# A change to a kernel

A Trainium2 kernel in Tile. Each change is traced through the code before it is run; then its result is given, and at the end why.

## The inputs

From the reference program:

~~~python
D_MODEL = 1024
BATCH = 1
SEQ = 2048
DEPTH = 1
HEAD_DIM = 64
N_Q_HEADS = 8
N_KV_HEADS = 2
Q_PER_KV = N_Q_HEADS // N_KV_HEADS
ATTN_WIDTH = N_Q_HEADS * HEAD_DIM
KV_WIDTH = N_KV_HEADS * HEAD_DIM
WINDOW = 128
ATTN_BLOCK = 128
ROPE_THETA = 10000.0
SSM_HEADS = 8
SSM_HEAD_DIM = 64
SSM_WIDTH = SSM_HEADS * SSM_HEAD_DIM
SSM_GROUPS = 2
HEADS_PER_GROUP = SSM_HEADS // SSM_GROUPS
D_STATE = 128
CONV_WIDTH = 4
CHUNK = 128
CONV_CH = SSM_WIDTH + 2 * SSM_GROUPS * D_STATE
MIX_WIDTH = ATTN_WIDTH + SSM_WIDTH
IN_PROJ = ATTN_WIDTH + 2 * KV_WIDTH + SSM_WIDTH + CONV_CH + SSM_HEADS
D_FF = -(-8 * D_MODEL // (3 * 256)) * 256
N_MOD = 6
EPS = 1e-6
kernel_name = "hymba_swa_sink_ssd_adaln_layer"
~~~

The reference program's inputs, by name, type and shape:

~~~text
x: float32 [1, 2048, 1024]
c: float32 [1, 1024]
positions: int32 [1, 2048]
w_ada: float32 [1, 1024, 6144]
b_ada: float32 [1, 6144]
norm1_w: float32 [1, 1024]
w_in: float32 [1, 1024, 2312]
conv_w: float32 [1, 4, 1024]
conv_b: float32 [1, 1024]
dt_bias: float32 [1, 8]
a_log: float32 [1, 8]
d_skip: float32 [1, 8]
attn_sinks: float32 [1, 8]
ssm_norm_w: float32 [1, 512]
w_out: float32 [1, 1024, 1024]
norm2_w: float32 [1, 1024]
w_gate_up: float32 [1, 1024, 5632]
w_down: float32 [1, 2816, 1024]
final_norm_w: float32 [1024]
~~~

## The kernel

This version passes the check below. Parts that the changes do not touch are left out, as marked.

~~~python
import math
from contextlib import ExitStack, nullcontext
import numpy as np
import concourse.bass as bass
import concourse.tile as tile
from concourse import mybir
from concourse.masks import make_identity
from concourse._compat import with_exitstack
F32 = mybir.dt.float32
F32R = mybir.dt.float32r
I32 = mybir.dt.int32
AF = mybir.ActivationFunctionType
ALU = mybir.AluOpType
P = 128
S = 2048
D = 1024
KT = D // P
T = 512
NB = S // T
NT = T // P
FF = 2816
NF = FF // P
G = 4
EPS = 1e-6
NEG = -1e30
RAW, SPLIT = 5, 6
TMP, M1, M2, M4 = 8, 3, 8, 4
MIX, RATIO_UP = 1.1, 0.64
HALF = 32
ROPE_THETA = 10000.0
TWO_PI_1 = 6.25
TWO_PI_2 = float((np.float32(2 * math.pi - 6.25).view(np.int32) & np.int32(-4096)).view(np.float32))
TWO_PI_3 = float(np.float32(2 * math.pi - TWO_PI_1 - TWO_PI_2))
PI_IN = float(np.nextafter(np.float32(math.pi), np.float32(0)))
ROUND = 1.5 * 2.0 ** 23
@with_exitstack
def hymba_layer(ctx, tc, xT, crow, pos, wada, wadk, vecs, rows, wq, wkv, wz, wx, wo, wgu, wd4, wd2, outT):
    nc = tc.nc
    cst = ctx.enter_context(tc.tile_pool(name="cst", bufs=1))
    wt = ctx.enter_context(tc.tile_pool(name="wt", bufs=1))
    fw = ctx.enter_context(tc.tile_pool(name="fw", bufs=1))
    mixing, projecting, widening = ExitStack(), ExitStack(), ExitStack()
    sb = mixing.enter_context(tc.tile_pool(name="mix", bufs=1, side="right"))
    xp = widening.enter_context(tc.tile_pool(name="mxp", bufs=1))
    ip = projecting.enter_context(tc.tile_pool(name="inp", bufs=1, side="right"))
    pp = ctx.enter_context(tc.tile_pool(name="pp", bufs=1, space=bass.MemoryType.PSUM))
    dr = ctx.enter_context(tc.tile_pool(name="dr", bufs=1, space=bass.MemoryType.DRAM))
    def big(tag, bufs, dt=F32, pool=sb):
        return pool.tile([P, T], dt, name=tag, tag=tag, bufs=bufs)
    def pair(tag, bufs, dt=F32R, pool=sb):
        two = pool.tile([P, 2, T], dt, name=tag, tag=tag, bufs=bufs)
        return two[:, 0, :], two[:, 1, :]
    def bank(tag, bufs):
        return pp.tile([P, T], F32, name=tag, tag=tag, bufs=bufs)
    def dense():
        return bank("d", 4)
    def side_bank(i):
        return bank(("am", "at", "sm", "st")[i], 1)
    def tmp():
        return big("t", TMP, pool=fw)
    def sums(pool=fw):
        return big("acc", 1, pool=pool)
    class tiles:
        def __init__(self, pool, n1, n2, n4):
            self.pool, self.n1, self.n2, self.n4 = pool, n1, n2, n4
        def m1(self):
            return small([P, 2 * P], "m1", self.n1, pool=self.pool)
        def m2(self):
            return big("m2", self.n2, pool=self.pool)
        def m4(self):
            return self.pool.tile([P, 2, T], F32R, name="m4", tag="m4", bufs=self.n4)
    common, extra = tiles(sb, M1, M2, M4), tiles(xp, 3, 9, 4)
    def norm_bank():
        return dense()
    def small(shape, name, bufs=2, dt=F32, pool=sb):
        return pool.tile(shape, dt, name=name, tag=name, bufs=bufs)
    def const(shape, name, dt=F32, pool=sb):
        return pool.tile(shape, dt, name=name, tag=name, bufs=1)
    vec = const([P, 124], "vec", pool=cst)
    nc.sync.dma_start(vec, vecs)
    row = const([P, 32], "row")
    nc.sync.dma_start(row, rows.broadcast_to([P, 32]))
    posi = const([P, S // P], "posi", I32, pool=ip)
    nc.sync.dma_start(posi, pos)
    b_ada, n1w, n2w, fw_ = vec[:, 0:48], vec[:, 48:56], vec[:, 56:64], vec[:, 64:72]
    conv_w = vec[:, 72:104].rearrange("p (c i) -> p c i", i=4)
    conv_b, snw, ccol = vec[:, 104:112], vec[:, 112:116], vec[:, 116:124]
    dt_bias, a_log, d_skip, sinks = (row[:, i * 8:(i + 1) * 8] for i in range(4))
    ident = const([P, P], "ident", pool=cst)
    make_identity(nc, ident)
    ones = const([P, P], "ones", pool=cst)
    nc.gpsimd.memset(ones, 1.0)
    upper = const([P, P], "upper")
    nc.gpsimd.affine_select(out=upper, in_=ones, pattern=[[1, P]], compare_op=ALU.is_ge, fill=0.0,
                            base=0, channel_multiplier=-1)
    later_f = big("s", 3, pool=fw)[:, 0:P]
    nc.gpsimd.affine_select(out=later_f, in_=ones, pattern=[[-1, P]], compare_op=ALU.is_ge, fill=0.0,
                            base=-1, channel_multiplier=1)
    later_r = const([P, P], "later_r", F32R)
    nc.vector.tensor_copy(later_r, later_f)
    later = later_r.bitcast(F32)
    amask = const([P, 3 * P], "amask")
    nc.gpsimd.memset(amask, 0.0)
    for before in (amask[:, 0:P], amask[:, 2 * P:3 * P]):
        nc.gpsimd.affine_select(out=before, in_=before, pattern=[[1, P]], compare_op=ALU.is_ge, fill=NEG, base=-1,
                                channel_multiplier=-1)
    nc.gpsimd.affine_select(out=amask[:, P:2 * P], in_=amask[:, P:2 * P], pattern=[[-1, P]],
                            compare_op=ALU.is_ge, fill=NEG, base=0, channel_multiplier=1)
    halo = const([P, 8, 3], "halo", pool=ip)
    nc.gpsimd.memset(halo, 0.0)
    invf = const([P, HALF], "invf", pool=ip)
    freqs = np.float32(ROPE_THETA) ** (-np.arange(HALF, dtype=np.float32) / np.float32(HALF))
    for j in range(HALF):
        nc.gpsimd.memset(invf[:, j:j + 1], float(freqs[j]))
    csil = const([P, D], "csil", pool=ip)
    nc.sync.dma_start(csil, crow.broadcast_to([P, D]))
    def silu_c(i):
        cs, th = csil[:, i * T:(i + 1) * T], common.m2()
        nc.scalar.activation(th, cs, AF.Tanh, scale=0.5)
        nc.vector.scalar_tensor_tensor(cs, th, 1.0, cs, ALU.add, ALU.mult)
    def silu_columns():
        th = tmp()[:, 0:KT]
        nc.scalar.activation(th, ccol, AF.Tanh, scale=0.5)
        nc.vector.scalar_tensor_tensor(ccol, th, 1.0, ccol, ALU.add, ALU.mult)
    mod = const([P, 48], "mod", pool=cst)
    def ada(i, m):
        w = m().rearrange("p h t -> p (h t)").bitcast(F32)
        nc.sync.dma_start(w, wada[i])
        nc.vector.tensor_tensor_reduce(w, w, csil, 0.5, b_ada[:, i:i + 1], ALU.mult, ALU.add, mod[:, i:i + 1])
    def ada_loads(batch, ws):
        for w, src in zip(ws, wadk[batch]):
            nc.sync.dma_start(w.rearrange("p h t -> p (h t)"), src)
        return ws
    def ada_products(ws, out, ks):
        for k in ks:
            nc.tensor.matmul(out[0:1, :], ccol[:, k:k + 1], ws[k // 2][:, k % 2, :], start=k == 0, stop=k == KT - 1)
    def ada_columns(out, turned, d):
        line = tmp()[0:1, :]
        nc.scalar.copy(line, out[0:1, :])
        for j in range(4):
            nc.tensor.matmul(turned[:, 2 * j:2 * j + 2], line[:, j * P:(j + 1) * P], ones[0:1, 0:2], start=True, stop=True)
        got = turned[:, 0:8].rearrange("p (j k) -> p j k", k=2)[:, :, 0]
        for at, src in ((8 + d, got[:, 0:2]), (d, got[:, 2:4])):
            nc.vector.scalar_tensor_tensor(mod[:, at:at + 2], src, 0.5, b_ada[:, at:at + 2], ALU.mult, ALU.add)
        nc.vector.scalar_tensor_tensor(scl1[:, d:d + 2], mod[:, 8 + d:10 + d], 1.0, n1w[:, d:d + 2], ALU.add, ALU.mult)
    def ada_later(i):
        halves = [slice(0, T), slice(T, D)]
        ws = [big("aw", 2, pool=ip) for _ in halves]
        with tc.issue_after(last_fetched.ins):
            for w, hs in zip(ws, halves):
                nc.sync.dma_start(w, wada[i, :, hs])
        for _ in range(2):
            yield
        m, pt = mod[:, i:i + 1], small([P, 1], "part", 2, pool=ip)
        with tc.issue_after(first_done.ins):
            for w, hs, src, dst in zip(ws, halves, (b_ada[:, i:i + 1], pt), (pt, m)):
                nc.vector.tensor_tensor_reduce(w, w, csil[:, hs], 0.5, src, ALU.mult, ALU.add, dst)
        yield
    dsh = const([P, 4], "dsh", pool=cst)
    scl1 = const([P, 8], "scl1", pool=ip)
    scl2 = const([P, 8], "scl2", pool=cst)
    sh1, gate1, sh2, gate2 = (mod[:, i * 8:(i + 1) * 8] for i in (0, 2, 3, 5))
    cos = const([P, S // P, HALF], "cos", pool=ip)
    sin = const([P, S // P, HALF], "sin", pool=ip)
    posf = const([P, S // P], "posf", pool=ip)
    def rope_tables(lo, hi):
        n = (hi - lo) * HALF
        def work():
            return common.m2()[:, 0:n]
        ang = work()
        nc.vector.tensor_tensor(ang.rearrange("p (t j) -> p t j", j=HALF),
                                posf[:, lo:hi].unsqueeze(2).broadcast_to([P, hi - lo, HALF]),
                                invf.unsqueeze(1).broadcast_to([P, hi - lo, HALF]), ALU.mult)
        angles = []
        for dst, turn in ((sin, 0.0), (cos, 0.25)):
            k, r = work(), work()
            nc.vector.tensor_scalar(k, ang, 1.0 / (2 * math.pi), turn, ALU.mult, ALU.add)
            nc.vector.tensor_scalar(k, k, ROUND, None, ALU.add)
            nc.vector.tensor_scalar(k, k, ROUND, turn, ALU.subtract, ALU.subtract)
            nc.vector.scalar_tensor_tensor(r, k, -TWO_PI_1, ang, ALU.mult, ALU.add)
            nc.vector.scalar_tensor_tensor(r, k, -TWO_PI_2, r, ALU.mult, ALU.add)
            nc.vector.scalar_tensor_tensor(r, k, -TWO_PI_3, r, ALU.mult, ALU.add)
            rope_tables.last = nc.vector.tensor_scalar(r, r, PI_IN, -PI_IN, ALU.min, ALU.max)
            angles.append((dst, r))
        for dst, r in angles:
            nc.scalar.activation(dst[:, lo:hi, :].rearrange("p t j -> p (t j)"), r, AF.Sin)
    def rsqrt(y, ms, n, eng=nc.vector, tag="rsq", pool=cst):
        scr = small([P, 3, n], tag, 1, pool=pool)
        a, b, xh = (scr[:, i, :] for i in range(3))
        nc.vector.tensor_scalar(a.bitcast(I32), ms.bitcast(I32), 1, None, ALU.logical_shift_right)
        nc.vector.tensor_scalar(y.bitcast(I32), a.bitcast(I32), -1.0, float(0x5F3759DF), ALU.mult, ALU.add)
        if eng is nc.gpsimd:
            eng.tensor_scalar(xh, ms, -0.5, 0.0, ALU.mult, ALU.add)
            for _ in range(3):
                eng.tensor_tensor(a, y, y, ALU.mult)
                eng.tensor_tensor(b, a, xh, ALU.mult)
                eng.tensor_scalar(a, b, 1.0, 1.5, ALU.mult, ALU.add)
                eng.tensor_tensor(y, a, y, ALU.mult)
            return
        for _ in range(3):
            nc.vector.tensor_tensor(a, y, y, ALU.mult)
            nc.vector.scalar_tensor_tensor(b, a, -0.5, ms, ALU.mult, ALU.mult)
            nc.vector.scalar_tensor_tensor(y, b, 1.5, y, ALU.add, ALU.mult)
    def split(x, into):
        hi, lo = into
        nc.scalar.activation(hi, x, AF.Copy)
        split.last = nc.vector.tensor_tensor(lo, x, hi.bitcast(F32), ALU.subtract)
        return hi, lo
    split_d = {}
    def weight(src, n, key, store, eng=nc.gpsimd):
        two = wt.tile([P, 2, 528], F32R, name="w", tag="w", bufs=SPLIT)
        hi, lo = two[:, 0, :n], two[:, 1, :n]
        if key in split_d:
            nc.sync.dma_start(two[:, :, :n].bitcast(F32), split_d[key])
            return hi, lo
        raw = wt.tile([P, 528], F32, name="raw", tag="raw", bufs=RAW)
        nc.sync.dma_start(raw[:, :n], src)
        nc.scalar.activation(hi, raw[:, :n], AF.Copy)
        eng.tensor_tensor(lo, raw[:, :n], hi.bitcast(F32), ALU.subtract)
        if store:
            split_d[key] = dr.tile([P, 2, n], F32, name="w_" + "_".join(str(k) for k in key))
            nc.sync.dma_start(split_d[key], two[:, :, :n].bitcast(F32))
        return hi, lo
    def mm3(out, ahi, alo, bhi, blo, first, last):
        nc.tensor.matmul(out, ahi, bhi, start=first, stop=False)
        nc.tensor.matmul(out, ahi, blo, start=False, stop=False)
        mm3.last = nc.tensor.matmul(out, alo, bhi, start=False, stop=last)
    def square_into(acc, x, first, eng=nc.gpsimd, tmp=tmp):
        if first:
            nc.scalar.activation(acc, x, AF.Square)
        else:
            sq = tmp()[:, 0:x.shape[1]]
            nc.scalar.activation(sq, x, AF.Square)
            eng.tensor_tensor(acc, acc, sq, ALU.add)
    def rstd(acc, eng=nc.vector, st=None):
        st, n = norm_bank() if st is None else st, acc.shape[1] // P
        for t in range(n):
            nc.tensor.matmul(st[:, 2 * t:2 * t + 2], acc[:, t * P:(t + 1) * P], ones[:, 0:2], start=True, stop=True)
        return root_of(st, n, eng)
    def root_of(st, n, eng=nc.vector):
        ms = small([P, NT], "ms", 1, pool=cst)[:, 0:n]
        nc.vector.tensor_scalar(ms, st[:, 0:2 * n].rearrange("p (t k) -> p t k", k=2)[:, :, 0], 1.0 / D, EPS,
                                ALU.mult, ALU.add)
        y = small([P, NT], "rstd", 5, pool=cst)[:, 0:n]
        rsqrt(y, ms, n, eng)
        return y
    def quick_root(st, n, pool):
        scr = small([P, 4, NT], "qr", 2, pool=pool)
        ms, root, y, a = (scr[:, i, 0:n] for i in range(4))
        nc.vector.tensor_scalar(ms, st[:, 0:2 * n].rearrange("p (t k) -> p t k", k=2)[:, :, 0], 1.0 / D, EPS,
                                ALU.mult, ALU.add)
        nc.scalar.activation(root, ms, AF.Sqrt)
        nc.vector.reciprocal(y, root)
        nc.vector.tensor_tensor(a, y, y, ALU.mult)
        nc.vector.scalar_tensor_tensor(a, a, -0.5, ms, ALU.mult, ALU.mult)
        nc.vector.scalar_tensor_tensor(y, a, 1.5, y, ALU.add, ALU.mult)
        return y
    def spread(y, eng=nc.vector, bc=None):
        dg, n = tmp(), y.shape[1]
        for t in range(n):
            spread.last = eng.tensor_scalar(dg[:, t * P:(t + 1) * P], ident, y[:, t:t + 1], 0.0, ALU.mult, ALU.add)
        bc = (norm_bank() if bc is None else bc)[:, 0:n * P]
        nc.tensor.matmul(bc, ones, dg[:, 0:n * P], start=True, stop=True)
        return bc
    def modulated(x, bc, scale, shift, into):
        h = tmp()
        nc.vector.scalar_tensor_tensor(h, x, scale, bc, ALU.mult, ALU.mult)
        hi, lo = into
        nc.scalar.activation(hi, h, AF.Identity, bias=shift)
        modulated.last = nc.vector.scalar_tensor_tensor(lo, h, shift, hi.bitcast(F32), ALU.add, ALU.subtract)
        return hi, lo
    def load_x(b, d):
        x = tmp()
        load_x.last = nc.sync.dma_start(x, xT[b, d])
        return x
    def halved(two):
        return two[:, 0, :], two[:, 1, :]
    taken = [0]
    def operand():
        group = taken[0] // 4 % 3
        taken[0] += 1
        return pair(f"hl{group}", 4, pool=xp if group == 2 else ip)
    def norm1(b, h):
        acc = sums()
        for d in range(KT):
            square_into(acc, load_x(b, d), d == 0)
        yield
        y = rstd(acc)
        yield
        bc = big("bc", 1, pool=xp)
        nc.scalar.copy(bc, spread(y))
        yield
        for d in range(KT):
            h.append(modulated(load_x(b, d), bc, scl1[:, d:d + 1], sh1[:, d:d + 1], operand()))
        yield
    q_d = [dr.tile([P, T], F32, name=f"q{t}") for t in range(S // P)]
    z_d = [dr.tile([P, T], F32, name=f"z{t}") for t in range(S // P)]
    kv_d = [dr.tile([P, 2 * P], F32, name=f"kv{t}") for t in range(S // P)]
    xs_d = [dr.tile([8, P, T], F32, name=f"xs{b}") for b in range(NB)]
    dt_of = {}
    def staged():
        return small([P, 256], "so", 6, pool=ip)
    def rope(dst, src, heads, gt, eng=nc.gpsimd):
        s4 = src.rearrange("p (h two j) -> p h two j", two=2, j=HALF)
        d4 = dst.rearrange("p (h two j) -> p h two j", two=2, j=HALF)
        tm = big("s", 3, pool=fw)[:, :heads * 64]
        t4 = tm.rearrange("p (h two j) -> p h two j", two=2, j=HALF)
        c = cos[:, gt, :].unsqueeze(1).broadcast_to([P, heads, HALF])
        s = sin[:, gt, :].unsqueeze(1).broadcast_to([P, heads, HALF])
        for i in range(2):
            nc.vector.tensor_tensor(d4[:, :, i, :], s4[:, :, i, :], c, ALU.mult)
            nc.vector.tensor_tensor(t4[:, :, i, :], s4[:, :, 1 - i, :], s, ALU.mult)
        for i, op in ((0, ALU.subtract), (1, ALU.add)):
            eng.tensor_tensor(d4[:, :, i, :], d4[:, :, i, :], t4[:, :, i, :], op)
    def tokens(b, h, name, srcs, n, toks, bank_of=lambda i: dense()):
        per = 2 if n == 256 else 1
        banks = [bank_of(i) for i in range(len(toks) // per)]
        plan = [(i, t, banks[i // per][:, i % per * n:i % per * n + n]) for i, t in enumerate(toks)]
        for kp in range(KT // 2):
            whi, wlo = weight(srcs[kp], 2 * n, (name, kp), b == (0 if name[0] == "z" else 1) and toks[-1] == NT - 1)
            for e in range(2):
                k, cs = 2 * kp + e, slice(e * n, (e + 1) * n)
                for i, t, out in plan:
                    ts = slice(t * P, (t + 1) * P)
                    mm3(out, h[k][0][:, ts], h[k][1][:, ts], whi[:, cs], wlo[:, cs],
                        k == 0 and i % per == 0, k == KT - 1 and i % per == per - 1)
            if kp < KT // 2 - 1 and (per == 2 or kp % 2):
                yield
        return [(t, out) for _, t, out in plan]
    def queries(b, h):
        yield from two_parts(b, h, "q", wq, lambda part, t, ps: query(b, part, t, ps))
    def query(b, part, t, ps):
        q = staged()
        rope(q, ps, 4, b * NT + t)
        nc.sync.dma_start(q_d[b * NT + t][:, part * 256:part * 256 + 256], q)
    def two_parts(b, h, name, src, done):
        store, banks = b == (0 if name == "z" else 1), [None, None]
        for kh in range(2):
            for part in range(2):
                if kh == 0:
                    banks[part] = [dense(), dense()]
                outs = [banks[part][t // 2][:, t % 2 * 256:t % 2 * 256 + 256] for t in range(NT)]
                for kp in (2 * kh, 2 * kh + 1):
                    whi, wlo = weight(src[part][kp], 512, (f"{name}{part}", kp), store)
                    for e in range(2):
                        k, cs = 2 * kp + e, slice(e * 256, (e + 1) * 256)
                        for t, out in enumerate(outs):
                            ts = slice(t * P, (t + 1) * P)
                            mm3(out, h[k][0][:, ts], h[k][1][:, ts], whi[:, cs], wlo[:, cs],
                                k == 0 and t % 2 == 0, k == KT - 1 and t % 2 == 1)
                    if kp % 2 == 0:
                        yield
                if kh:
                    for t, out in enumerate(outs):
                        done(part, t, out)
                yield
    def first_columns(h):
        dt_of[0] = small([P, NT, 8], "dt", 3)
        qb, kb = [dense(), dense(), side_bank(2), side_bank(3)], [dense(), dense()]
        for k in range(KT):
            ws, e, ends = first_ws[k // 2], k % 2, (k == 0, k == KT - 1)
            cs, kvs = slice(e * 256, e * 256 + 256), slice(e * 264, e * 264 + 264)
            for t in range(NT):
                ts = slice(t * P, (t + 1) * P)
                for c in range(2):
                    mm3(qb[t][:, c * 256:c * 256 + 256], h[k][0][:, ts], h[k][1][:, ts], ws[c][0][:, cs], ws[c][1][:, cs],
                        ends[0] and c == 0, ends[1] and c == 1)
            for t in range(2):
                ts = slice(t * P, (t + 1) * P)
                mm3(kb[t][:, 0:264], h[k][0][:, ts], h[k][1][:, ts], ws[2][0][:, kvs], ws[2][1][:, kvs], *ends)
            yield
        for t, ps in enumerate(kb):
            key_value(0, t, ps, nc.vector)
        for t, ps in enumerate(qb):
            q = extra.m2()
            rope(q, ps, 8, t, nc.vector)
            nc.sync.dma_start(q_d[t], q)
    def key_value(b, t, ps, eng=nc.gpsimd):
        kv = staged()
        rope(kv[:, 0:P], ps[:, 0:P], 2, b * NT + t, eng)
        nc.scalar.copy(kv[:, P:2 * P], ps[:, P:2 * P])
        nc.vector.tensor_tensor(dt_of[b][:, t, :], ps[:, 2 * P:2 * P + 8], dt_bias, ALU.add)
        nc.sync.dma_start(kv_d[b * NT + t], kv)
    def keys_values(b, h, halves=(0, 1), bank_of=lambda i: dense()):
        if b and 0 in halves:
            dt_of[b] = small([P, NT, 8], "dt", 3)
        for half in halves:
            for t, ps in (yield from tokens(b, h, "kv", wkv, 264, (2 * half, 2 * half + 1), bank_of)):
                key_value(b, t, ps)
            yield
    def convolved(b, h):
        for c in range(8):
            ps = dense()
            for half in range(2):
                if half:
                    yield
                whi, wlo = weight(wx[c, half], T, ("x", c, half), b == 0, nc.gpsimd if half else nc.vector)
                for i in range(4):
                    k = 4 * half + i
                    ws = slice(i * P, (i + 1) * P)
                    mm3(ps, whi[:, ws], wlo[:, ws], h[k][0], h[k][1], k == 0, k == KT - 1)
            cin = small([P, T + 3], "cin", 2, pool=ip)
            nc.gpsimd.tensor_copy(cin[:, 0:3], halo[:, c, :])
            nc.scalar.copy(cin[:, 3:T + 3], ps)
            nc.gpsimd.tensor_copy(halo[:, c, :], cin[:, T:T + 3])
            cv, th, o = big("s", 3, pool=fw), big("s", 3, pool=fw), big("sx", 2, pool=ip)
            nc.scalar.activation(cv, cin[:, 0:T], AF.Identity, scale=conv_w[:, c, 0:1], bias=conv_b[:, c:c + 1])
            nc.scalar.activation(th, cin[:, 1:1 + T], AF.Copy, scale=conv_w[:, c, 1:2])
            nc.vector.scalar_tensor_tensor(cv, ps, conv_w[:, c, 3:4], cv, ALU.mult, ALU.add)
            nc.vector.scalar_tensor_tensor(th, cin[:, 2:2 + T], conv_w[:, c, 2:3], th, ALU.mult, ALU.add)
            nc.gpsimd.tensor_tensor(cv, cv, th, ALU.add)
            nc.scalar.activation(th, cv, AF.Tanh)
            nc.vector.scalar_tensor_tensor(o, th, 1.0, cv, ALU.add, ALU.mult)
            nc.sync.dma_start(xs_d[b][c], o)
            yield
    def gated(b, h):
        def gate(part, t, ps):
            z, th = staged(), big("s", 3, pool=fw)[:, 0:256]
            nc.scalar.activation(th, ps, AF.Tanh, scale=0.5)
            nc.vector.scalar_tensor_tensor(z, th, 1.0, ps, ALU.add, ALU.mult)
            nc.sync.dma_start(z_d[b * NT + t][:, part * 256:part * 256 + 256], z)
        yield from two_parts(b, h, "z", wz, gate)
    spill = [dr.tile([8, P, T], F32, name=f"mix{b}") for b in range(NB)]
    mid = [dr.tile([8, P, T], F32, name=f"mid{b}") for b in range(NB)]
# ... lines 425 to 460 left out
    def bc64(v):
        return v.unsqueeze(2).broadcast_to([P, 8, 64])
    def by_head(x):
        return x.rearrange("p (h d) -> p h d", d=64)
    def attentions(b, m):
        late = []
        def values_of(sms, slots, t):
            got = {}
            def turn(half):
                pT = [m.m4().rearrange("p h t -> p (h t)").rearrange("p (b j k) -> p b j k", b=4, j=2)
                      for _ in range(2)]
                for j in range(2):
                    transposed(sms[2 * half + j], pT, len(slots), j)
                yield
                if half == 0:
# ... lines 476 to 482 left out
        def load(t):
            q, kv = m.m2(), m.m1()
            nc.sync.dma_start(kv, kv_d[b * NT + t])
            nc.sync.dma_start(q, q_d[b * NT + t])
            return q, kv
# ... lines 488 to 521 left out
    def load_values(kv, slot):
        v = kv[:, P:2 * P].rearrange("p (r d) -> p r d", d=64)
        vhi, vlo = (v_ring[:, at:at + 256].rearrange("p (r d) -> p r d", d=P)[:, :, 0:64]
                    for at in (slot * 192, (2 + slot) * 192))
        nc.scalar.copy(vhi, v)
        nc.gpsimd.tensor_tensor(vlo, v, vhi.bitcast(F32), ALU.subtract)
    def scores(m, st, qhi, qlo, slots, mask, pair_of):
        mx = st[:, 0, :]
        ns = len(slots)
        mask = mask.rearrange("p (s k) -> p s k", k=P)
        banks = [bank("am", 1), bank("at", 1)]
# ... lines 533 to 541 left out
        for e in range(2):
            sm = m.m2().rearrange("p (r s k) -> p r s k", r=2, k=P)
            for r in range(2):
                i = 2 * (2 * pair_of + e) + r
                sc = banks[r][:, 2 * e * P:(2 * e + ns) * P].rearrange("p (s k) -> p s k", k=P)
                nc.vector.tensor_tensor_reduce(sm[:, r, 0:ns, :], sc, mask, 1.0, sinks[:, i:i + 1],
                                               ALU.add, ALU.max, mx[:, i:i + 1])
            sms.append(sm)
        return sms
    def probabilities(st, sms, slots, pair_of):
        heads = range(4 * pair_of, 4 * pair_of + 4)
        mx, nm, den, es = (st[:, i, 4 * pair_of:4 * pair_of + 4] for i in range(4))
        ns = len(slots)
        nc.vector.tensor_scalar(nm, mx, -1.0, None, ALU.mult)
        nc.vector.tensor_tensor(es, sinks[:, 4 * pair_of:4 * pair_of + 4], nm, ALU.add)
# ... lines 557 to 565 left out
    def transposed(sm, pT, ns, at):
        ps = bank(("am", "at")[at], 1)
        for s in range(ns):
            for r in range(2):
                nc.tensor.transpose(ps[:, (2 * s + r) * P:(2 * s + r + 1) * P], sm[:, r, s, :], ident)
        ps = ps[:, :2 * P * ns].rearrange("p (b k) -> p b k", k=P)
        hi, lo = (pT[i][:, 0:2 * ns, at, :] for i in range(2))
        nc.scalar.activation(hi, ps, AF.Copy)
        nc.vector.tensor_tensor(lo, ps, hi.bitcast(F32), ALU.subtract)
    def values(out, pT, slots, half):
        po = bank("am", 1)[:, 0:2 * P]
        for s, slot in enumerate(slots):
            for r in range(2):
                b = 2 * s + r
                vhi, vlo = (v_ring[:, at:at + P] for at in (slot * 192 + r * 64, (2 + slot) * 192 + r * 64))
                phi, plo = (pT[i][:, b].rearrange("p j q -> p (j q)") for i in range(2))
                mm3(po, vhi, vlo, phi, plo, b == 0, b == 2 * len(slots) - 1)
        nc.scalar.copy(out[:, half * 2 * P:(half + 1) * 2 * P], po)
    def ssds(b, stepping, m):
        def load(t):
            xl = m.m4().bitcast(F32).rearrange("p h t -> p (h t)").rearrange("p (c t) -> p c t", c=8)
            z, ts = m.m2(), slice(t * P, (t + 1) * P)
            nc.sync.dma_start(xl, xs_d[b][:, :, ts].rearrange("c p t -> p c t"))
            nc.sync.dma_start(z, z_d[b * NT + t])
            return [xl[:, c, :] for c in range(8)], z
# ... lines 591 to 595 left out
        def factors(t, g):
            hs, u = slice(4 * g, 4 * g + 4), m.m4()
            uhi, ulo = u[:, 0, :], u[:, 1, :]
            nc.vector.tensor_tensor(uhi.rearrange("p (h l) -> p h l", h=4), ub,
                                    ahi[:, t, hs].bitcast(F32).unsqueeze(2).broadcast_to([P, 4, P]), ALU.mult)
            nc.gpsimd.tensor_tensor(ulo.rearrange("p (h l) -> p h l", h=4), ub,
                                    alo[:, t, hs].unsqueeze(2).broadcast_to([P, 4, P]), ALU.mult)
            return uhi, ulo
        def decays(u, cbt):
            sg = bank("sm", 1)
            nc.tensor.matmul(sg, later_r, u[0], start=True, stop=False)
            nc.tensor.matmul(sg, later_r, u[1], start=False, stop=True)
            dm = m.m2()
            nc.scalar.activation(dm, sg, AF.Exp)
            d3 = dm.rearrange("p (h l) -> p h l", h=4)
            nc.vector.tensor_tensor(d3, d3, cbt.unsqueeze(1).broadcast_to([P, 4, P]), ALU.mult)
            return dm
        def turned(y, o, ts):
            ps = bank("st", 1)
            for c in range(4):
                nc.tensor.transpose(ps[:, c * P:(c + 1) * P], y[:, c * P:(c + 1) * P], ident)
            o3 = o.rearrange("p (c t) -> p c t", c=4)
            for c in range(4):
                nc.scalar.activation(o3[:, c, :], ps[:, c * P:(c + 1) * P], AF.Copy, scale=snw[:, c:c + 1])
            nc.sync.dma_start(dst[4:8, :, ts].rearrange("c p t -> p c t"), o3)
        for t in range(NT):
# ... lines 622 to 647 left out
            if out:
                turned(*out)
                yield
            ms.append(decays(u, cbt[:, 1, :]))
            if t + 1 < NT:
                nxt = load(t + 1)
# ... lines 654 to 699 left out
    def mixed(b, mix, cs, into):
        for c in cs:
            m = tmp()
            nc.sync.dma_start(m, spill[b][c])
            mix.append(split(m, into(c)))
    def out_proj(b, y_of, mix, bank_of, acc, norm=None, each=lambda c: None):
        for c in range(KT):
# ... lines 707 to 722 left out
        def root():
            y_of[b] = rstd(acc, st=norm and norm())
        if norm is None:
            pending.append([4 if b else 9, root])
        else:
            for _ in range(2):
# ... lines 729 to 731 left out
    act_d = [dr.tile([NF, 2, P, T], F32, name=f"act{s}") for s in range(2)]
    flip = [0]
    def lower(lo, x, hi):
        flip[0] += 1
        eng = nc.vector if flip[0] % 2 else nc.gpsimd
        eng.tensor_tensor(lo, x, hi.bitcast(F32), ALU.subtract)
    def halves(x, eng):
        two = wt.tile([P, 2, 528], F32R, name="w", tag="w", bufs=SPLIT)
        hi, lo = two[:, 0, 0:T], two[:, 1, 0:T]
        nc.scalar.activation(hi, x, AF.Copy)
        eng.tensor_tensor(lo, x, hi.bitcast(F32), ALU.subtract)
        return hi, lo
    def load_w(src):
        raw = wt.tile([P, 528], F32, name="raw", tag="raw", bufs=RAW)[:, 0:T]
        nc.sync.dma_start(raw, src)
        return raw
    def operand_tiles(ops, pool, names):
        for n in names:
            ops[n] = [pair("b", 4 * len(names), pool=pool) for _ in range(4)]
    def scaled(s, k, bc, which):
        h = {}
        for i, j in which:
            d = k + 4 * i
            x = h[i, j] = tmp()
            scaled.last = nc.sync.dma_start(x, mid[2 * s + j][d])
            nc.vector.scalar_tensor_tensor(x, x, scl2[:, d:d + 1], bc[j], ALU.mult, ALU.mult)
        return h
    def shifted(into, x, sh):
        hi, lo = into
        nc.scalar.activation(hi, x, AF.Identity, bias=sh)
        nc.vector.scalar_tensor_tensor(lo, x, sh, hi.bitcast(F32), ALU.add, ALU.subtract)
    def kept(into, x, eng=nc.gpsimd):
        hi, lo = into
        nc.scalar.activation(hi, x, AF.Copy)
        eng.tensor_tensor(lo, x, hi.bitcast(F32), ALU.subtract)
    def shift_of(k, i):
        return sh2[:, k + 4 * i:k + 4 * i + 1]
    def operands_first(s, ops, bc):
        for k in range(4):
            h = scaled(s, k, bc, ((0, 0), (1, 0)))
            shifted(ops["b11"][k], h[0, 0], shift_of(k, 0))
            shifted(ops["b21"][k], h[1, 0], shift_of(k, 1))
            yield
    def operands_between(s, ops, bc):
        for k in range(4):
            h = scaled(s, k, bc, ((0, 0), (0, 1)))
            nc.vector.tensor_tensor(h[0, 1], h[0, 1], h[0, 0], ALU.subtract)
            kept(ops["t1"][k], h[0, 1])
            yield
    raw_d = [[dr.tile([P, T], F32, name=f"raw_{n}{k}") for n in ("b22", "t3", "t2", "t4")] for k in range(4)]
    def sums_ahead(s, bc):
        for k in range(4):
            h = scaled(s, k, bc, ((1, 1), (0, 1), (0, 0), (1, 0)))
            t3, t2, t4 = h[0, 1], h[0, 0], h[1, 0]
            nc.vector.scalar_tensor_tensor(t3, h[1, 1], dsh[:, k:k + 1], h[0, 1], ALU.add, ALU.subtract)
            nc.vector.scalar_tensor_tensor(t2, h[0, 0], shift_of(k, 0), t3, ALU.add, ALU.add)
            nc.vector.scalar_tensor_tensor(t4, h[1, 0], shift_of(k, 1), t2, ALU.add, ALU.subtract)
            for to, x in zip(raw_d[k], (h[1, 1], t3, t2, t4)):
                nc.sync.dma_start(to, x)
            yield
    def operands_kept(ops):
        for k in range(4):
            got = []
            for n, src in zip(("t2", "t3", "b22", "t4"), (2, 1, 0, 3)):
                x = tmp()
                scaled.last = nc.sync.dma_start(x, raw_d[k][src])
                got.append((n, x))
            for n, x in got:
                if n == "b22":
                    shifted(ops[n][k], x, shift_of(k, 1))
                else:
                    kept(ops[n][k], x, nc.vector if n == "t2" else nc.gpsimd)
# ... lines 804 to 818 left out
    def product(out, a, b, first, ks=range(4)):
        for k in ks:
            ks = slice(k * P, (k + 1) * P)
            ahi, alo = a[0][:, ks], a[1][:, ks]
            bhi, blo = b[k]
            nc.tensor.matmul(out, ahi, bhi, start=first and k == 0, stop=False, skip_group_check=True)
            nc.tensor.matmul(out, ahi, blo, start=False, stop=False, skip_group_check=True)
            mm3.last = nc.tensor.matmul(out, alo, bhi, start=False, stop=k == 3, skip_group_check=True)
# ... lines 827 to 861 left out
        def turn(i):
            if not fresh:
                out, w, name, new = turns[i]
                product(out, w, ops[name], new)
# ... lines 866 to 886 left out
    def acts(b, g, dn):
        got = []
        for i in range(G if g < 5 else NF - 5 * G):
            a = tmp()
            nc.sync.dma_start(a, act_d[b // 2][g * G + i, b % 2])
            hi, lo = pair("a", 8, pool=dn)
            nc.scalar.activation(hi, a, AF.Copy)
            lower(lo, a, hi)
            got.append((hi, lo))
        return got
    def down(b, dn, x_pool):
# ... lines 898 to 900 left out
        def residual():
            c = len(x2)
            x2.append(big("s", 3, pool=fw) if c < 3 and b == 0 else big("x2", 8, pool=x_pool))
            nc.sync.dma_start(x2[c], mid[b][c])
        order = (0, 1, 2, 3, 4, 5) if b == NB - 1 else (0, 1, 5, 2, 3, 4)
        for at_group, g in enumerate(order):
            n = G if g < 5 else NF - 5 * G
            act = acts_ahead.pop((b, g)) if (b, g) in acts_ahead else acts(b, g, dn)
            def next_tokens():
                if at_group < 5:
                    to = b, order[at_group + 1]
                elif b % 2 == 0:
                    to = b + 1, 0
                else:
                    return
                acts_ahead[to] = acts(*to, dn)
# ... lines 917 to 972 left out
            with tc.manual_schedule(engines={mybir.EngineType.DVE}):
                ends = []
                for part, ts in enumerate((slice(0, T // 2), slice(T // 2, T))):
                    acc = side_bank(part)
                    ends.append(final(ts, acc, part == 1))
                    for c in range(KT):
                        columns(c, ts, ws[c // 2], c % 2 * n * P, acc)
# ... lines 980 to 987 left out
    def norm_of_block_before(b):
        if b - 1 in finish_of:
            with tc.issue_after(mm3.last.ins):
                next(finish_of[b - 1], None)
    def drain(side):
        for _ in side:
            pass
    def opening():
        acc, h, x0 = tmp(), [], []
        for d in range(KT):
            x = extra.m2()
            x0.append(x)
            nc.sync.dma_start(x, xT[0, d])
        nc.vector.tensor_copy(posf, posi)
# ... lines 1002 to 1006 left out
        def fetched(kp):
            raws = [wt.tile([P, 528], F32, name="raw", tag="raw", bufs=RAW)[:, 0:n] for n in (T, T, 528)]
            for raw, src in zip(raws, (wq[0][kp], wq[1][kp], wkv[kp])):
                fetched.last = nc.sync.dma_start(raw, src)
            return raws
        def rows_of(d, tile):
            got = [tile().rearrange("p h t -> p (h t)").bitcast(F32) for _ in range(2)]
            for w, i in zip(got, (8 + d, d)):
                nc.sync.dma_start(w, wada[i])
            return got
        def reduced(i, w):
            nc.vector.tensor_tensor_reduce(w, w, csil, 0.5, b_ada[:, i:i + 1], ALU.mult, ALU.add, mod[:, i:i + 1])
        def scale_of(d):
            nc.vector.scalar_tensor_tensor(scl1[:, d:d + 1], mod[:, 8 + d:9 + d], 1.0, n1w[:, d:d + 1],
                                           ALU.add, ALU.mult)
        def vectors(d, rows):
            reduced(8 + d, rows[0])
            reduced(d, rows[1])
            scale_of(d)
        def pair_ready(kp, raws):
            ds, ws, xs = (2 * kp, 2 * kp + 1), [], []
            for raw in raws:
                two = wt.tile([P, 2, 528], F32R, name="w", tag="w", bufs=SPLIT)
                ws.append((two[:, 0, 0:raw.shape[1]], two[:, 1, 0:raw.shape[1]]))
            for i in range(2):
                nc.scalar.activation(ws[i][0], raws[i], AF.Copy)
            for d in ds:
                x = tmp()
                nc.vector.scalar_tensor_tensor(x, x0[d], scl1[:, d:d + 1], bc, ALU.mult, ALU.mult)
                h.append(operand())
                nc.scalar.activation(h[d][0], x, AF.Identity, bias=sh1[:, d:d + 1])
                xs.append(x)
            nc.scalar.activation(ws[2][0], raws[2], AF.Copy)
            for i, d in enumerate(ds):
                nc.vector.tensor_tensor(ws[i][1], raws[i], ws[i][0].bitcast(F32), ALU.subtract)
                nc.vector.scalar_tensor_tensor(h[d][1], xs[i], sh1[:, d:d + 1], h[d][0].bitcast(F32), ALU.add, ALU.subtract)
            nc.gpsimd.tensor_tensor(ws[2][1], raws[2], ws[2][0].bitcast(F32), ALU.subtract)
            first_ws.append(ws)
        rows0, rows1 = rows_of(0, common.m4), rows_of(1, common.m4)
        raws = [fetched(0)]
        spare = []
        for _ in range(4):
            taken[0] += 1
            spare.append(ip.tile([P, 2, T], F32R, name="hl0", tag="hl0", bufs=4).bitcast(F32))
# ... lines 1051 to 1062 left out
        pair_ready(0, raws[0])
        raws.append(fetched(1))
        rows6, rows7 = rows_of(6, common.m4), rows_of(7, common.m4)
        next(main)
# ... lines 1067 to 1070 left out
        pair_ready(1, raws[1])
        raws.append(fetched(2))
        next(main)
        next(main)
        pair_ready(2, raws[2])
        raws.append(fetched(3))
        next(main)
        next(main)
# ... lines 1079 to 1093 left out
    def rest_of_ada():
        for i in (*range(16, 24), *range(32, 40), *range(24, 32), *range(40, 48)):
            yield from ada_later(i)
            if i == 39:
                nc.vector.scalar_tensor_tensor(scl2, mod[:, 32:40], 1.0, n2w, ALU.add, ALU.mult)
            if i == 31:
                nc.vector.tensor_tensor(dsh, sh2[:, 4:8], sh2[:, 0:4], ALU.subtract)
        nc.vector.tensor_scalar(gate2, gate2, 0.5, None, ALU.mult)
    y_of, sides, due, pending, ada_rest = {}, [], [0.0], [], []
    def tick(ratio):
        for entry in list(pending):
            entry[0] -= 1
            if entry[0] == 0:
                pending.remove(entry)
                entry[1]()
        if ada_rest:
            next(ada_rest[0], None)
        due[0] += ratio
        while due[0] >= 1.0:
            due[0] -= 1.0
            while sides and next(sides[0], sides) is sides:
                sides.pop(0)
    def beside(main, ratio):
        for i, _ in enumerate(main):
            yield i
            tick(ratio)
    def run(main, ratio):
        drain(beside(main, ratio))
    def finish(last):
        while last in sides:
            if next(sides[0], sides) is sides:
                sides.pop(0)
    def both(*gens):
        live = list(gens)
        while live:
            for g in list(live):
                if next(g, g) is g:
                    live.remove(g)
                else:
                    yield
    stepping = {}
    def prepared(b):
        stepping[b] = steps(b)
        next(stepping[b])
    def norm_ahead(b, at):
        h = []
        g = norm1(b, h)
        next(g)
        pending.extend([[n, lambda: next(g)] for n in at])
        return h
    def take(g, n):
        for _ in range(n):
            next(g)
    with tc.manual_schedule(engines={mybir.EngineType.PE}):
        with tc.issue_after(first_done.ins):
# ... lines 1149 to 1151 left out
            with tc.issue_after(last_fetched.ins):
                nxt = norm_ahead(1, (12, 18, 19))
            pending.append([14, lambda: rope_tables(NT, S // P)])
        prepared(0)
        att = attentions(0, common)
        sides.append(att)
        run(convolved(0, h), 0.5)
        run(gated(0, h), 0.5)
# ... lines 1160 to 1168 left out
        mix1 = both(attentions(1, common), ssds(1, stepping[1], extra))
        sides.append(mix1)
        h = nxt
        ada_rest.append(rest)
        run(queries(2, h), MIX)
        run(keys_values(2, h), MIX)
# ... lines 1175 to 1189 left out
        finish(mix1)
        sides.append(attentions(2, common))
        run(keys_values(3, h, (0,)), 0.5)
        mixed(1, mix, range(KT), lambda c: operand() if c % 2 else halved(extra.m4()))
# ... lines 1194 to 1198 left out
        bp = early.enter_context(tc.tile_pool(name="b0", bufs=1, reuse_waits="tile"))
# ... lines 1200 to 1202 left out
        for i in beside(convolved(3, h), 0.5):
            if i == 6:
                drain(firsts)
                bcs.append(spread(y_of[1], bc=side_bank(3)))
                firsts = operands_between(0, ops, bcs)
            if i == 12:
# ... lines 1209 to 1220 left out
    def quads(s, ops, banks, behind, before_last=None):
        for f in range(NF):
            if before_last and f == NF - 1:
                before_last()
            yield from quad(s, f, ops, banks(f), f == 0, f == behind)
    bp = early.enter_context(tc.tile_pool(name="b0l", bufs=1, reuse_waits="tile"))
# ... lines 1227 to 1236 left out
    op = outputs.enter_context(tc.tile_pool(name="op", bufs=1, side="right", reuse_waits="tile"))
    mixes, ops = {2: [], 3: []}, {}
    def output(b, each=lambda c: None):
        yield from out_proj(b, y_of, mixes[b], lambda c: side_bank(c % 2), sums(op), lambda: side_bank(2), each)
    def loaded(b, c):
        mixed(b, mixes[b], (c,), lambda c: pair("mo", 11, pool=op))
    def first_output():
        for c in range(KT):
            loaded(2, c)
            if c % 2:
                yield
        yield from output(2, lambda c: loaded(3, c - 5) if c > 4 else None)
    def second_output():
        for c in range(3, KT):
            loaded(3, c)
            if c % 2:
                yield
        yield from output(3)
    def first_operands():
        bc = big("bc", 1, pool=op)
        nc.scalar.copy(bc, spread(y_of[2], bc=side_bank(3)))
        yield from operands_first(1, ops, [bc])
    def last_operands():
        bcs = [spread(y_of[2 + j], bc=side_bank(j)) for j in range(2)]
        yield from operands_last(1, ops, bcs)
    sides.append(first_output())
    drain(beside(main, 0.5))
    early.close()
    dn = ctx.enter_context(tc.tile_pool(name="dn", bufs=1, reuse_waits="tile"))
    with tc.tile_pool(name="b1", bufs=1, reuse_waits="tile") as bp, ExitStack() as late:
# ... lines 1267 to 1269 left out
        for b in range(2):
            for _ in beside(down(b, dn, dn), 0.3 if last else 0.55):
                if not sides and last is None:
                    outputs.close()
                    bp = late.enter_context(tc.tile_pool(name="b1l", bufs=1, reuse_waits="tile"))
                    operand_tiles(ops, bp, ("t1", "b22", "t3", "t2", "t4"))
                    last = last_operands()
                    sides.append(last)
        finish(last)
        def next_acts():
            acts_ahead[2, 0] = acts(2, 0, dn)
# ... lines 1281 to 1284 left out
    x3 = ctx.enter_context(tc.tile_pool(name="x3", bufs=1, reuse_waits="tile"))
    drain(down(3, dn, x3))
_OUTS = [((1, S, D), "float32")]
def _layout(x, c, positions, w_ada, b_ada, norm1_w, w_in, conv_w, conv_b, dt_bias, a_log, d_skip, attn_sinks,
# ... lines 1289 to 1293 left out
    out["pos"] = a(positions[0].reshape(S // P, P).T)
    out["wada"] = a(w_ada[0].T.reshape(48, P, D))
    wk = w_ada[0].reshape(D, 6, 4, 2 * P)
    out["wadk"] = a(np.stack([np.concatenate([wk[:, 1, 1], wk[:, 0, 1]], axis=1)])
# ... lines 1298 to 1306 left out
    def moving(m, n):
        return m.reshape(4, 2, P, -1, n).transpose(3, 0, 2, 1, 4).reshape(-1, 4, P, 2 * n)
# ... lines 1309 to 1311 left out
    def chunks(m, n):
        return m.reshape(2, 4, P, n, P).transpose(3, 0, 2, 1, 4).reshape(n, 2, P, 512)
# ... lines 1314 to 1323 left out
def build(nc, arrays):
    args = [nc.dram_tensor(f"in_{n}_dram", v.shape, mybir.dt.from_np(v.dtype), kind="ExternalInput").ap()
            for n, v in arrays.items()]
    out = nc.dram_tensor("out_0_dram", (NB, KT, P, T), F32, kind="ExternalOutput").ap()
    with tile.TileContext(nc, schedule_with_timeline_sim=True) as tc:
        hymba_layer(tc, *args, out)
def kernel(**inputs):
    import concourse.bacc as _bacc
    from concourse.bass_utils import run_bass_kernel_spmd as _run
    arrays = _layout(**{k: np.asarray(v) for k, v in inputs.items()})
    nc = _bacc.Bacc("TRN2", target_bir_lowering=False, num_devices=1, dynamic_dma_scratch_size=1024)
    build(nc, arrays)
    r = _run(nc, [{f"in_{n}_dram": v for n, v in arrays.items()}], core_ids=[0])
    got = r.results[0]["out_0_dram"]
    return np.ascontiguousarray(got.transpose(0, 3, 1, 2)).reshape(1, S, D)
~~~

## The check

Each version is built for the chip and then run in the instruction-level simulator with its race detector on. The run must end, and the outputs must be finite and agree with the reference within bounds. A version can fail by a data race, a semaphore race, a deadlock, NaN or inf, wrong values, a read of memory that it has not written, or a refusal by the build. The simulator fills memory that was never written with NaN and refuses most reads of bytes that still belong to an earlier tile. Tile gives a tile its slot at its first write; tiles of one tag take their slots in the order in which the code first writes them, while other ready work may be reordered; a deadlock over slots is found when the kernel is built.

## Change 1, to the kernel above

~~~diff
--- before.py
+++ after.py
@@ -148,7 +148,7 @@
         ws = [big("aw", 2, pool=ip) for _ in halves]
         with tc.issue_after(last_fetched.ins):
             for w, hs in zip(ws, halves):
-                nc.sync.dma_start(w, wada[i, :, hs])
+                nc.scalar.dma_start(w, wada[i, :, hs])
         for _ in range(2):
             yield
         m, pt = mod[:, i:i + 1], small([P, 1], "part", 2, pool=ip)
@@ -207,7 +207,12 @@
         split.last = nc.vector.tensor_tensor(lo, x, hi.bitcast(F32), ALU.subtract)
         return hi, lo
     split_d = {}
+    owed = []
+    def settle(keep=0):
+        while len(owed) > keep:
+            nc.sync.dma_start(*owed.pop(0))
     def weight(src, n, key, store, eng=nc.gpsimd):
+        settle(1)
         two = wt.tile([P, 2, 528], F32R, name="w", tag="w", bufs=SPLIT)
         hi, lo = two[:, 0, :n], two[:, 1, :n]
         if key in split_d:
@@ -219,7 +224,7 @@
         eng.tensor_tensor(lo, raw[:, :n], hi.bitcast(F32), ALU.subtract)
         if store:
             split_d[key] = dr.tile([P, 2, n], F32, name="w_" + "_".join(str(k) for k in key))
-            nc.sync.dma_start(split_d[key], two[:, :, :n].bitcast(F32))
+            owed.append((split_d[key], two[:, :, :n].bitcast(F32)))
         return hi, lo
     def mm3(out, ahi, alo, bhi, blo, first, last):
         nc.tensor.matmul(out, ahi, bhi, start=first, stop=False)
~~~

### Trace

1. Hunk 1: in `ada_later`, the two loads of `wada[i, :, hs]` into tag "aw" (pool `ip`, 2 slots, [128, 512] fp32) move from `nc.sync` to `nc.scalar`.
Hunk 2: new list `owed` and `settle(keep)`; `weight` begins with `settle(1)`, which issues all but the newest owed store on `nc.sync`.
Hunk 3: the store of the split weight (tag "w", `SPLIT` = 6 slots) to DRAM tile `split_d[key]` is queued in `owed` and no longer issued at once.

2. Is hunk 1 legal? The DMA is fp32 DRAM to fp32 SBUF, with no cast and no transpose. The Trainium skill, "DMA: Bandwidth & Descriptors", states that a DMA issued from ACT takes the hardware descriptor path just as one from SP does. The reader `tensor_tensor_reduce(w, w, csil[:, hs], ...)` takes the same tile `w`, so Tile orders it after the load whichever queue issues it.

3. Does the lost edge matter? `tc.issue_after(last_fetched.ins)` binds only instructions on that instruction's engine; `fetched.last` is an `nc.sync` DMA, so the scalar loads get no edge. For i = 16 both slots are free and the loads may issue early; `wada` is an input. For i = 17 the slots free after the two reduces of i = 16, which follow `first_done` and need `csil` from `silu_c`, whose Tanh runs on ScalarE. Tile gives the slot at the first write and reorders ready work, so a load with no slot is placed after those reduces are scheduled, behind the work they depend on. No cycle shows in the printed lines; the definition of `first_done` is left out.

4. When is each store traced? Call the `weight` calls n = 1, 2, .... A storing call n appends its entry at the end. Call n+1 settles with the length at 1 for a first entry: nothing goes. In a run of storing calls the length is 2 at call n+2, so entry n goes there. `convolved(0, h)`: ("x",0,0) is appended at call 1, ("x",0,1) at call 2, ("x",0,0) is issued at call 3. At call 16, ("x",7,1) is appended with ("x",7,0) still owed. `gated(0, h)` stores too (`b == 0` for "z"), so its first two calls flush both.

5. Can the late store read a reused slot? The tile object is held in `owed`, and its release depends on all accessors, the store included. With a delay of two allocations and 6 slots, tile n+6 is traced after store n. That holds while storing calls continue.

6. What happens when storing calls stop? `settle(1)` leaves one entry for ever unless another append follows. Order in `two_parts`: kh 0: z0/0, z0/1, z1/0, z1/1; kh 1: z0/2, z0/3, z1/2, z1/3. After block 0, ("z1",2) and ("z1",3) are owed. Block 1 `queries` stores (`store = b == 1` for "q") and flush them. In `tokens`, "kv" stores when `b == 1` and `toks[-1] == NT - 1`: half 0 has `toks` (0,1) and stores nothing, half 1 has (2,3) and stores kv/0 to kv/3.

7. Half 0 of block 1 makes 4 non-storing calls. If it follows `queries(1, h)`, ("q1",3) is tile n, the 4 calls are n+1 to n+4, kv/0 is appended at n+5 and call n+6 settles ("q1",3) before it allocates. The store of tile n is traced just ahead of tile n+6. This fits 6 slots.

8. The final storing call has no successor. All "x" and "z" keys are stored in block 0, all "q" and "kv" keys in block 1; blocks 2 and 3 have `store` false. The last of these appends, ("kv",3) or ("q1",3) according to the order in lines 1160 to 1168, which are left out, stays in `owed` while only non-storing calls follow. `settle` is new, and the diff shows its only call, with `keep` 1; nothing calls `settle()` with 0. That store is not traced before the block 2 reloads.

9. Who reads it? `split_d[key] = dr.tile(...)` is still set at the append, so `if key in split_d` is true. Block 2 runs `run(queries(2, h), MIX)` and `run(keys_values(2, h), MIX)`, covering every q and kv key. For the stranded key, `nc.sync.dma_start(two[:, :, :n].bitcast(F32), split_d[key])` reads a DRAM tile ([128, 2, 528] fp32 for kv/3) that no earlier instruction writes. The SBUF tile of that entry has by then only its matmul readers; even if its slot stays held, the five others serve, so no deadlock arises from it.

10. Ranking. The read of the unwritten `split_d` tile happens on every schedule, in block 2. Its NaN fill would reach the block 2 projections and then the output, but the unwritten read comes first. A slot stall in step 7 depends on unseen order and is only possible; hunk 1 shows no fault. The version should fail at the reload of the last stored weight.

Verdict before the run: it reads memory that it has not written, or goes out of bounds (chance of passing: 3 in 100).

### Result

The version produced NaN or inf.

~~~text
NonfiniteError: w_kv_3_2742 has 135168 nan elements, 100%
~~~

## Trying a fix

Steps 8 and 9 found it: the named tile `w_kv_3` is ("kv",3), and 135168 = 128 * 2 * 528 is all of it. A repair must issue the newest owed store before any reload; `settle(1)` is the place, since every reload enters `weight` there.

~~~diff
--- before.py
+++ after.py
@@ -213,5 +213,5 @@
             nc.sync.dma_start(*owed.pop(0))
     def weight(src, n, key, store, eng=nc.gpsimd):
-        settle(1)
+        settle(1 if store else 0)
         two = wt.tile([P, 2, 528], F32R, name="w", tag="w", bufs=SPLIT)
         hi, lo = two[:, 0, :n], two[:, 1, :n]
~~~

Reloads in blocks 1 to 3 pass `store` false, so every owed store is traced before the read that needs it. The storing calls keep their delay, and a non-storing call now empties `owed` before it allocates, so a slot waits on no untraced store. The remaining risk is hunk 1: many of its ScalarE-queued loads likely run after the point where the first run stopped, and the added store changes the schedule. A pass is likely. Chance of passing: 86 in 100.

The patched version passed the check.

The run confirms the diagnosis: with `settle(1 if store else 0)` the version passes in the simulator; the patched version was not run on a chip. The patch cures the fault and keeps the deferral between storing calls, giving up only the one-entry delay at non-storing calls. "before any reload" asks too much: the store is needed only before the reload of its own key. Hunk 1 was never run alone, so it is not proven by itself.

## Why change 1 failed

The deciding rule comes from the code: `split_d[key]` marks a DRAM tile as ready to reload, so its store needs to be issued before the first reload of that key in the branch `if key in split_d`. Before the change, `weight` issued the store in the same call that created the tile.

A chip would be harmed too (not run): it would multiply leftover DRAM bytes as the kv weights of k = 6 and 7 in block 2.

The trace in hindsight. Steps 8 and 9 decided it. Step 10 placed the failure rightly, at the unwritten tile and ahead of the output. Only the kind named in the verdict was off: the run reported the fault as NaN, in the DRAM tile itself. Step 9's "only its matmul readers" leaves out the subtraction that reads `hi`. The message settles step 8's open choice: of the two, ("kv",3), not ("q1",3), was the later. The slot stall of step 7 and the cycle doubted in step 3 did not appear: the version built and ran, and the patched version keeps the `nc.scalar` loads. Steps 3, 7 and 8 rested on left-out lines.

To carry over. When stores are deferred into a list flushed only by later appends, follow each entry, and above all the last: find what issues its store before the first reload of its DRAM tile.
